# A change to a kernel

A Trainium2 kernel in Tile. Each change is traced through the code before it is run; then its result is given, and at the end why.

## The inputs

From the reference program:

~~~python
D_MODEL = 1024
BATCH = 1
SEQ = 512
DEPTH = 2
GRID_W = 64
CTX_LEN = 256
HEAD_DIM = 64
ATTN_W = D_MODEL // 2
N_Q_HEADS = ATTN_W // HEAD_DIM
N_KV_HEADS = max(1, N_Q_HEADS // 4)
GQA_GROUP = N_Q_HEADS // N_KV_HEADS
KV_W = N_KV_HEADS * HEAD_DIM
ROPE_AXIS_DIM = HEAD_DIM // 2
ROPE_THETA = 10000.0
Q_BLOCK = 128
FOURIER_W = D_MODEL // 4
FOURIER_GROUPS = 4
FOURIER_GROUP_DIM = FOURIER_W // FOURIER_GROUPS
HYENA_W = D_MODEL - ATTN_W - FOURIER_W
HYENA_BANDS = 16
HYENA_EMB = 1 + 2 * HYENA_BANDS
HYENA_FILTER_W = 64
HYENA_FAST_DECAY = 0.3
HYENA_SLOW_DECAY = 1.5
HYENA_TARGET = 1e-2
MIX_W = ATTN_W + FOURIER_W + HYENA_W
Q0 = 0
K0 = ATTN_W
V0 = K0 + KV_W
F0 = V0 + KV_W
H0 = F0 + FOURIER_W
IN_W = H0 + 3 * HYENA_W
D_FF = int(math.ceil(8 * D_MODEL / 3 / 128)) * 128
NORM_EPS = 1e-6
DEPTH_2 = 1
N_HEADS_DIL = D_MODEL // (2 * HEAD_DIM)
N_HEADS_NA = D_MODEL // (2 * HEAD_DIM)
WIDTH_DIL = N_HEADS_DIL * HEAD_DIM
WIDTH_NA = N_HEADS_NA * HEAD_DIM
NA_Q_ROWS = 4
def setup_inputs(seed=0):
    out = dict(first_inputs(seed))
    for name, value in second_inputs(seed + 1).items():
        if name != "x":
            out[name + "_2"] = value
    return out
def setup_inputs(seed=0):
    import zlib
    import numpy as np
    out = dict(_drawn_inputs(seed))
    spreads = {}
    factors = {'g_q': 8.0,
     'g_k': 8.0,
     'b_hy_conv': 7.871,
     'hy_b1': 2.955,
     'hy_fr1': 8.0,
     'hy_b2': 3.051,
     'hy_fr2': 8.0,
     'b_ffn_conv': 2.693,
     'g_out_dil_2': 3.976,
     'g_out_na_2': 4.962,
     'norm_ffn_g_2': 3.495,
     'b_group_2': 8.0,
     'b_router_2': 8.0,
     'norm_final_g_2': 2.915}
    for name, (base, spread) in spreads.items():
        noise = np.random.default_rng([zlib.crc32(name.encode()), seed]).standard_normal(out[name].shape)
        drawn = base * np.exp(spread * noise) if base else spread * noise
        out[name] = jnp.asarray(drawn.astype(out[name].dtype))
    for name, factor in factors.items():
        out[name] = (out[name] * factor).astype(out[name].dtype)
    return out
~~~

## The kernel

This version passes the check below. Parts that the changes do not touch are left out, as marked.

~~~python
import math
from collections import deque
from contextlib import contextmanager
import numpy as np
import concourse.bass as bass
import concourse.tile as tile
from concourse import mybir
F32 = mybir.dt.float32
F32R = mybir.dt.float32r
I32 = mybir.dt.int32
BF16 = mybir.dt.bfloat16
AF = mybir.ActivationFunctionType
ALU = mybir.AluOpType
AX = mybir.AxisListType
# ... lines 15 to 24 left out
    hi = np.ldexp(np.round(m * 4096.0) / 4096.0, e)
    r = v - hi
    m, e = np.frexp(r)
    lo = np.ldexp(np.round(m * 4096.0) / 4096.0, e)
# ... lines 29 to 43 left out
    hf, hi, tf = [], [], []
# ... lines 45 to 50 left out
    hf, hi = (np.stack(_split(np.stack(t, 1))).reshape(2, 128, 1024) for t in (hf, hi))
# ... lines 52 to 84 left out
    ac = ((tok % 64).astype(f)[:, None] * inv[None]).astype(np.float64)
# ... lines 86 to 126 left out
    I = {k: np.asarray(v) for k, v in I.items()}
# ... lines 128 to 189 left out
    for o, cb, k0, nk in ((0, 1, 0, 384), (384, 0, 0, 256), (640, 3, 256, 256)):
        k = k0 + np.arange(nk)
        kc, kr = k // 8, k % 8
# ... lines 193 to 201 left out
class FM:
    def __init__(s, K, nb, c=True, name="f"):
# ... lines 204 to 213 left out
    def xb(s, p, kb):
        return s.x[p][kb // 2][:, kb % 2]
    def cb(s, p, kb):
        return s.c[p][kb // s.cn][:, kb % s.cn]
# ... lines 218 to 225 left out
class Kern:
    def __init__(K, tc, A, off, out, dbg=None):
        K.tc, K.nc, K.A, K.off, K.out = tc, tc.nc, A, off, out
        K.dbg = dbg or {}
        K.n = 0
        K.bal = 0.0
        K.gate = None
        K.marks = []
    def pg(K, shape, dt, name):
        return K.pp.tile(shape, dt, tag="pg", name=name)
    def bank(K, shape, dt=F32, name="ps", tag="b"):
        return K.ps.tile(shape, dt, tag=tag, name=name, bufs=K.PS[tag])
    @contextmanager
    def psum(K, **tags):
        with K.tc.tile_pool(name="ps", bufs=1, space=PSUM, reuse_waits="tile") as K.ps:
            K.PS = tags
            yield
    def sm(K, shape, name, dt=F32, bufs=4):
        return K.sp.tile(shape, dt, tag=name, name=name, bufs=bufs)
    def t2(K, shape, name, dt=F32):
        return K.sq.tile(shape, dt, tag="t2", name=name, bufs=K.B_t2)
    def te(K, shape, name, dt=F32):
        return K.sq.tile(shape, dt, tag="te", name=name, bufs=K.B_te)
    def v(K, name, a=0, b=None):
        o, n = K.off[name]
        return K.cv[:, o + a:o + (n if b is None else b)]
    def phase(K, name):
        K.marks.append((name, K.nc.cur_bb.bb.instructions[-1].name))
# ... lines 254 to 260 left out
        K.lastmm = mm(out, st[1], mv[0], start=False, stop=stop)
    def wload(K, src, pg=None, off=None, pool=False):
# ... lines 263 to 268 left out
        if pg:
            hi, lo = pg([128, 1024], F32R, "whx"), pg([128, 1024], F32R, "wlx")
        else:
            hi = K.wp.tile([128, 1024], F32R, tag="whi", name="whi", bufs=K.NW)
            lo = K.wp.tile([128, 1024], F32R, tag="wlo", name="wlo", bufs=K.NW)
        nc.scalar.activation(hi, raw, AF.Copy)
        (nc.gpsimd if pool else nc.vector).tensor_tensor(lo, raw, hi.bitcast(F32), op=ALU.subtract)
# ... lines 276 to 279 left out
    def split(K, hi, lo, src, eng=None):
        nc = K.nc
        nc.scalar.activation(hi, src, AF.Copy)
        (eng or nc.vector).tensor_tensor(lo, src, hi.bitcast(F32), op=ALU.subtract)
    def rsqrt(K, v, n, mul, add, name="rs", bufs=4):
        nc = K.nc
        s = K.sm([128, n], name + "s", bufs=bufs)
        nc.vector.tensor_scalar(s, v, mul, add, op0=ALU.mult, op1=ALU.add)
# ... lines 288 to 290 left out
    def setup(K):
        nc, A = K.nc, K.A
        nv = A["cv"].shape[1]
        K.cv = K.cp.tile([128, nv], F32, name="cv")
        nc.sync.dma_start(K.cv, A["cv"])
        K.ident = K.cp.tile([128, 128], F32, name="ident")
        nc.sync.dma_start(K.ident, A["ident"])
        K.identr = K.cp.tile([128, 128], F32R, name="identr")
        nc.vector.tensor_copy(K.identr, K.ident)
        K.nf = 0
        K.sgn = K.cp.tile([128, 19], F32, name="sgn")
        nc.sync.dma_start(K.sgn, A["sgn"])
        K.alt = K.cp.tile([128, 4, 4], F32R, name="alt")
        nc.vector.tensor_copy(K.alt.rearrange("p a b -> p (a b)"), K.sgn[:, 0:16])
        K.hyrn = [[None, None], [None, None]]
        K.hyk = [[None, None], [None, None]]
        K.hyq = [[None, None], [None, None]]
        K.cs = K.cp.tile([128, 8, 32], F32, name="cs")
# ... lines 309 to 311 left out
        K.mhalf = K.cp.tile([128, 16], F32, name="mhalf")
        nc.vector.memset(K.mhalf, -0.5)
        K.md = [[K.dp.tile([2, 1024], F32, name=f"md{i}{g}") if g in (2, 5) else None for g in range(6)] for i in range(2)]
        K.mc = [[None if g in (2, 5) else K.cp.tile([128, 8, 2], F32, name=f"mc{i}{g}") for g in range(6)] for i in range(2)]
        K.xd = K.dp.tile([768, 1024], F32, name="xd")
    def setup3(K):
        K.rope = K.cp.tile([128, 2, 4, 64], F32, name="rope")
        K.nc.sync.dma_start(K.rope.rearrange("p a b c -> p (a b c)"), K.A["rope"])
    def xsrc(K, tb, first):
        if first:
# ... lines 322 to 327 stand in the diff
            for k in range(8):
                w = K.rm.tile([128, 1024], F32, tag="rawm", name="wm", bufs=K.NRM) if ahead else K.pg([128, 1024], F32, "wm")
                d = nc.sync.dma_start(w, A["wmod"][i, k * 128:k * 128 + 128, g * 1024:g * 1024 + 1024])
                if ahead:
                    K.gated(d, K.modmm0)
# ... lines 333 to 338 stand in the diff
            nc.vector.tensor_tensor(mr, ps, bm[:, 0], op=ALU.add)
            if g in (1, 4):
                nc.vector.scalar_tensor_tensor(mr, mr, 1.0, bm[:, 1], op0=ALU.add, op1=ALU.mult)
            elif g in (2, 5):
                nc.vector.tensor_tensor(mr, mr, bm[:, 1], op=ALU.mult)
            if g in (2, 5):
                for r in range(2):
                    for t in range(4):
                        nc.sync.dma_start(K.md[i][g][r:r + 1, t * 256:t * 256 + 256], mr[32 * t + r:32 * t + r + 1, :])
            else:
                pt = K.bank([128, 2, 128], name="mpt", tag=tag)
                for h in range(2):
# ... lines 351 to 356 stand in the diff
        return t
    def mrow(K, i, g, tb):
        r = 0 if tb < 4 else 1
        return K.row(K.md[i][g][r:r + 1, :], f"mod{g}")
    def sumsq(K, src, ss):
        junk = K.sp.tile([128, 1024], BF16, tag="junk", name="junk", bufs=1)
        K.nc.scalar.activation(junk, src, AF.Square, accum_out=ss)
    def to_h(K, xs, tb0, h, cols, dst=None):
        nc = K.nc
        ss = K.sm([128, 2], "ss")
        for j, x in enumerate(xs):
# ... lines 368 to 370 left out
        for j, x in enumerate(xs):
            t = dst[j] if dst else K.pg([128, 1024], F32, "xn")
            nc.vector.tensor_scalar(t, x, r[:, j:j + 1], None, op0=ALU.mult)
            xn.append(t)
# ... lines 375 to 377 left out
        for kp in range(4):
            ps = K.bank([128, 2, 256], name="tps", tag="T")
            for q in range(2):
# ... lines 381 to 383 left out
                if g == "x":
                    hi, lo = (h.x[p][kp][:, q, c0:c0 + 256] for p in range(2))
                else:
                    hi, lo = (h.c[p][kp // 2][:, k % 4, :] for p in range(2))
# ... lines 388 to 400 left out
    def gated(K, ins, gate=None):
        gate = gate or K.gate
        if gate is not None:
            K.tc.add_manual_dep(ins.ins, gate.ins.name,
                                mybir.DependencyInfo(mybir.DependencyClass.NoSync, mybir.DependencyReason.DATA), reason="gate")
        return ins
    def ldr(K, shape, name, src, pg=None):
# ... lines 408 to 419 left out
    def butterfly(K, X, sg, names, pg=None):
        A, B = X
        pg = pg or K.pg
        Va = pg([128, 2, 2, 256], F32, names + "a")
        Vb = pg([128, 2, 2, 256], F32, names + "b")
        add, sub = ALU.add, ALU.subtract
# ... lines 426 to 433 left out
    def sums(K, P, names, pg=None):
# ... lines 435 to 446 left out
        nc.vector.tensor_scalar(a, ps, b, fr, op0=ALU.add, op1=ALU.mult)
# ... lines 448 to 458 left out
        return K.wp.tile(shape, dt, tag="whi", name=name, bufs=K.NW)
    def wlo(K, shape, dt, name):
        return K.wp.tile(shape, dt, tag="wlo", name=name, bufs=K.NW)
# ... lines 462 to 502 left out
    def filter(K, i, g, h2, w3, dec, hf):
        nc = K.nc
        n = 256 if g else 512
        nb = n // 128
# ... lines 507 to 528 left out
        for b in range(nb):
# ... lines 530 to 532 left out
            rb = (nb - b) % nb
# ... lines 534 to 549 left out
        for cb in range(2):
# ... lines 551 to 554 left out
        K.hyrn[i][g] = rn
# ... lines 556 to 559 left out
        K.hyq[i][g] = e
        sc = float(nb) / (2 * n)
        for b in range(nb):
            rb = (nb - b) % nb
            op = ALU.add if b == 0 else ALU.subtract
            nc.vector.tensor_tensor(e[:, :, nb - 1 + b], al[:, :, 0, b], al[:, :, 1, rb], op=op)
        nc.vector.tensor_scalar(e[:, :, nb - 1:2 * nb - 1], e[:, :, nb - 1:2 * nb - 1], sc, None, op0=ALU.mult)
        nc.vector.tensor_scalar(e[:, :, 0:nb - 1], e[:, :, nb:2 * nb - 1], -1.0, None, op0=ALU.mult)
        if nb == 4:
            V = K.butterfly(K.sums(Fs, "ksum", K.whi), 1, "kv", K.whi)
        else:
            t = K.whi([128, 2, 2, 256], F32, "kva")
            nc.vector.tensor_tensor(t[:, 0], Fs[0], Fs[1], op=ALU.add)
            nc.vector.tensor_tensor(t[:, 1], Fs[0], Fs[1], op=ALU.subtract)
            V = [t]
        kd = K.dp.tile([len(V), 128, 1024], F32, name=f"hyk{i}{g}")
        K.hyk[i][g] = kd
        for j, t in enumerate(V):
            nc.sync.dma_start(kd[j], t.rearrange("p a b c -> p (a b c)"))
        yield
    def dwconv(K, dst, ps, w, n):
        nc = K.nc
        nc.scalar.activation(dst, ps, AF.Identity, scale=w[1], bias=w[3])
        nc.vector.scalar_tensor_tensor(dst[:, 1:n], ps[:, 0:n - 1], w[0], dst[:, 1:n], op0=ALU.mult, op1=ALU.add)
        nc.vector.scalar_tensor_tensor(dst[:, 0:n - 1], ps[:, 1:n], w[2], dst[:, 0:n - 1], op0=ALU.mult, op1=ALU.add)
    def fm_prod(K, h, w, g, tag="b"):
        n = 512 if g == "x" else 256
        ps = K.bank([128, n], name="fps", tag=tag)
# ... lines 588 to 594 stand in the diff
        q = K.qkv_tiles(i)
        T1 = K.t2([128, 2, 4, 64], "rt1")
        T2 = K.t2([128, 2, 4, 64], "rt2")
        for s, nm in enumerate((f"gq{i}", f"gk{i}")):
# ... lines 599 to 607 left out
        def run(n=1):
            for _ in range(n):
                if side:
                    side.popleft()()
# ... lines 612 to 617 stand in the diff
                    ps = K.bank([128, 512], name="qps", tag="q")
                    for k in range(8):
# ... lines 620 to 626 left out
        for tb in range(6):
            ps = K.bank([128, 256], name="kvps", tag="q")
            for k in range(8):
# ... lines 630 to 643 stand in the diff
                side.extend(K.k_steps(i, q, kr[1], 1, T1, T2))
        K.fd = K.dp.tile([6, 128, 1024], F32, name=f"fd{i}")
        for b in range(2):
            w = K.wk(K.wload(A["win"][i, 6 + b]), 128)
            for g in gs:
                n = 512 if g == "x" else 256
                ps = K.fm_prod(h, w, g)
                hi, lo = (K.te([128, 512], "fs", F32R)[:, :n] for p in range(2))
                K.split(hi, lo, ps)
                for p, t in enumerate((hi, lo)):
# ... lines 654 to 659 stand in the diff
        for b in (0, 1, 2, 4, 3, 5):
            w = K.wk(K.wload(A["win"][i, 8 + b]), 128)
            for g in gs:
# ... lines 663 to 670 left out
                else:
                    b2 = b - 4
# ... lines 673 to 679 stand in the diff
        zv = z.rearrange("p t h (a b c) -> p t h a b c", a=2, b=2)
        xv = x.rearrange("p t h (a b c) -> p t h a b c", a=2, b=2)
        tv = tv.rearrange("p t (a b c) -> p t a b c", a=2, b=2)
        T, H = shape
# ... lines 684 to 691 left out
    def q_steps(K, i, q, ps, tb, T1, T2):
# ... lines 693 to 698 left out
        def s1():
            nc.scalar.activation(x2.rearrange("p a b -> p (a b)"), ps, AF.Copy)
            nc.scalar.activation(y2.rearrange("p a b -> p (a b)"), ps, AF.Square)
            nc.vector.tensor_reduce(ss, y2, axis=AX.X, op=ALU.add)
# ... lines 703 to 712 left out
        def s3():
            c0 = (tb % 4) * 128
            for hq in range(2):
# ... lines 716 to 719 left out
                pt = K.bank([128, 4, 128], F32R, "qtp", tag="T")
# ... lines 721 to 728 left out
    def k_steps(K, i, q, x, c, T1, T2):
        nc = K.nc
        T = 2 if c else 4
# ... lines 732 to 750 left out
        def s3(tb):
            t = K.t2([128, 2, 2, 2, 64], "kt", F32R)
            yv = y[:, tb].unsqueeze(2).to_broadcast([128, 2, 2, 64])
            nc.scalar.activation(t[:, 0], yv, AF.Copy)
            nc.vector.tensor_tensor(t[:, 1], yv, t[:, 0].bitcast(F32), op=ALU.subtract)
            pt = K.bank([128, 4, 128], F32R, "ktp", tag="T")
            for a in range(2):
                for hh in range(2):
                    nc.tensor.transpose(pt[:, 2 * a + hh], t[:, a, hh].rearrange("p a b -> p (a b)"), K.identr)
            for a in range(2):
                dst = ((q.KHc, q.KLc) if c else (q.KHx, q.KLx))[a]
                K.ev(dst[:, :, tb * 128:tb * 128 + 128], pt[:, 2 * a:2 * a + 2].bitcast(F32))
        return [s1, s2] + [(lambda tb=tb: s3(tb)) for tb in range(T)]
    def qkv_tiles(K, i):
        class Q:
            pass
        q = Q()
        q.Qx = [K.pg([128, 2, 512], F32R, f"qs{b}") for b in range(4)]
        q.Qc = [K.pg([128, 4, 256], F32R, f"qsc{b}") for b in range(2)] if i == 0 else None
        q.KHx = K.pg([128, 2, 512], F32R, "khx")
# ... lines 771 to 781 stand in the diff
        return t.rearrange({3: "p a b -> p (a b)", 4: "p a b c -> p (a b c)", 5: "p a b c d -> p (a b c d)"}[len(t.shape)])
    def ev(K, dst, src):
        K.n += 1
        if K.n % 2:
            K.nc.scalar.activation(dst, src, AF.Copy)
        else:
            K.nc.vector.tensor_copy(dst, src)
    def attn_unit(K, q, main, extra, vmain, vextra, dst, f32=False):
        nc = K.nc
        parts = 2 if extra else 1
        mx = K.sm([128, 2, 2], "mx")
        E, sp = [], []
        for j in range(2):
            n, kh, kl, bias, _ = main[j]
            s = K.bank([128, 512], name="sps", tag="S")[:, :n]
            nc.tensor.matmul(s, q[j], kh, start=True, stop=False)
            nc.tensor.matmul(s, q[j], kl, start=False, stop=True)
            e = K.te([128, 512], "E")[:, :n]
            if bias is None:
                nc.vector.tensor_reduce(mx[:, 0, j:j + 1], s, axis=AX.X, op=ALU.max, negate=True)
            else:
                nc.vector.tensor_tensor_reduce(out=e, in0=s, in1=bias, scale=-1.0, scalar=1e38, op0=ALU.add, op1=ALU.min,
                                               accum_out=mx[:, 0, j:j + 1])
                s = e
            E.append(e)
            sp.append(s)
# ... lines 808 to 817 left out
        sm = K.sm([128, 2, 2], "smx")
        for j in range(2):
            nc.scalar.activation(E[j], sp[j], AF.Exp, bias=nm[:, j:j + 1], scale=1.0 if main[j][3] is None else -1.0,
                                 accum_out=sm[:, 0, j:j + 1])
# ... lines 822 to 825 left out
        rr = K.sm([128, 2], "rr")
        nc.vector.reciprocal(rr, sm[:, 0])
        nb = len(vmain)
        if f32:
# ... lines 830 to 832 left out
            po = K.bank([128, 128], name="po", tag="o")
            for j in range(2):
                p = K.pg([128, 6, 128], F32, "ptf")
                for t, e, n in ((p[:, 0:4], E[j], 4), (p[:, 4:6], ex[:, j], 2)):
                    pt = K.bank([128, 4, 128], name="ptp", tag="T")[:, :n]
# ... lines 838 to 844 left out
        hi = K.pg([128, 4, 256], F32R, "pth")
        lo = K.pg([128, 4, 256], F32R, "ptl")
        for j in range(2):
# ... lines 848 to 851 left out
            pt = K.bank([128, 4, 128], name="ptp", tag="T")
# ... lines 853 to 856 left out
        if extra:
            for j in range(2):
                nc.gpsimd.tensor_tensor(ex[:, j], ex[:, j], rr[:, j:j + 1].to_broadcast([128, 256]), op=ALU.mult)
            pt = K.bank([128, 2, 2, 128], name="ptx", tag="T")
# ... lines 861 to 864 left out
            v = pt.rearrange("p b j c -> p b (j c)")
            K.split(xl[:, 0], xl[:, 1], v)
        po = K.bank([128, 256], name="po", tag="o")
        mm = []
        for b in range(nb):
            js = [j for j in range(2) if main[j][4] <= b < main[j][4] + main[j][0] // 128]
            c = slice(js[0] * 128, js[-1] * 128 + 128)
            for t in (hi, lo):
                mm.append((po[:, c], vmain[b], t[:, b, c], len(js)))
        if extra:
            for b in range(2):
                for p in range(2):
                    mm.append((po, vextra[b], xl[:, p, b], 2))
        mm.sort(key=lambda t: -t[3])
        for j, (o, v, t, _) in enumerate(mm):
            K.mark = nc.tensor.matmul(o, v, t, start=(j == 0), stop=(j == len(mm) - 1))
        t = K.t2([64, 256], "pvl")
        nc.scalar.activation(t, po[64:128], AF.Copy)
        dst(po[0:64], t)
    @staticmethod
    def drive(main, side, n):
        for _ in main:
            for _ in range(n):
                next(side, None)
        for _ in side:
# ... lines 890 to 921 stand in the diff
        Fc = None if last else K.ldr([128, 2, 2, 256], "Fc", K.fd[2], pg)
        bd = K.ldr([128, 2, 2, 128], "bd", A["bd64"], pg)
        wf = t2([128, 2, 256], "wf")
        nc.sync.dma_start(wf.rearrange("p a b -> p (a b)"), A["wfour"][i])
        wr = pg([128, 2, 2, 256], F32R, "wr")
        K.split(wr[:, 0], wr[:, 1], wf)
        tf = [[K.ldr([128, 2, 384], f"tf{p}{j}", A["ftab"][2 * p + j], pg) for j in range(2)] for p in range(2)]
        W = pg([128, 2, 512], F32R, "Wh"), pg([128, 2, 512], F32R, "Wl")
        for b in range(2):
# ... lines 931 to 934 left out
            K.split(W[0][:, b], W[1][:, b], ps)
        yield
        for g in (["x"] if last else ["x", "c"]):
            nb = 4 if g == "x" else 2
            ab = []
            for r in range(nb):
# ... lines 941 to 946 left out
                K.split(tl[0][:, r % 2], tl[1][:, r % 2], ps)
                ab.append((tl[0][:, r % 2], tl[1][:, r % 2]))
                if r % 2:
                    yield
            for ob in range(2):
                P = {}
                for r0 in range(0, nb, 2):
                    ps = K.bank([128, 2, 256], name="yps")
                    for j in range(2):
                        r = r0 + j
                        cls = r * (4 // nb)
                        for s in range(2):
                            st = tuple(ab[r][z][:, s * 256 + ob * 128:s * 256 + ob * 128 + 128] for z in range(2))
                            c0 = 128 if s == 0 else 0
                            mv = tuple(tf[z][cls // 2][:, cls % 2, c0:c0 + 256] for z in range(2))
                            K.mm3(ps[:, j], st, mv, s == 0, s == 1)
                        P[r] = ps[:, j]
                    yield
                y = t2([128, 512], "foy")
                if g == "x":
                    e = t2([128, 2, 256], "foe")
                    nc.scalar.activation(e[:, 0, 0:128], P[2][:, 0:128], AF.Copy)
                    nc.scalar.activation(e[:, 1], P[3], AF.Copy)
                    ac = t2([128, 2, 256], "foac")
                    nc.vector.tensor_tensor(ac[:, 0, 0:128], P[0][:, 0:128], e[:, 0, 0:128], op=ALU.add)
                    nc.vector.tensor_tensor(ac[:, 0, 128:256], P[0][:, 0:128], e[:, 0, 0:128], op=ALU.subtract)
                    nc.vector.tensor_tensor(ac[:, 1, 0:128], P[1][:, 0:128], e[:, 1, 0:128], op=ALU.add)
                    nc.vector.tensor_tensor(ac[:, 1, 128:256], P[1][:, 128:256], e[:, 1, 128:256], op=ALU.subtract)
                    nc.gpsimd.tensor_tensor(y[:, 0:256], ac[:, 0], ac[:, 1], op=ALU.add)
                    nc.vector.tensor_tensor(y[:, 256:512], ac[:, 0], ac[:, 1], op=ALU.subtract)
                else:
                    m = 2.0 ** 0.5
                    y = y[:, 0:256]
                    e = t2([128, 128], "foe")
                    nc.scalar.activation(e, P[0][:, 0:128], AF.Copy, scale=m)
                    nc.vector.scalar_tensor_tensor(y[:, 0:128], P[1][:, 0:128], m, e, op0=ALU.mult, op1=ALU.add)
                    nc.vector.scalar_tensor_tensor(y[:, 128:256], P[1][:, 0:128], -m, e, op0=ALU.mult, op1=ALU.add)
                K.split(out.part(0, ob, g), out.part(1, ob, g), y)
                yield
    def hyena(K, i, out, last, pg, t2):
        nc, A = K.nc, K.A
        hf = [K.ldr([128, 4, 2, 128], f"hf{p}", A["hftab"][p], pg) for p in range(2)]
        hi = [K.ldr([128, 4, 2, 128], f"hi{p}", A["hitab"][p], pg) for p in range(2)]
        for gi, g in enumerate(["x"] if last else ["x", "c"]):
            if gi:
                t = pg([128, 2, 2, 256], F32, "x0uc")
                K.gated(nc.sync.dma_start(K.flat(t), K.fd[5]))
                x0, u = t[:, 0], t[:, 1]
            else:
                x0, u = pg([128, 2, 512], F32, "x0"), pg([128, 2, 512], F32, "u")
                K.gated(nc.sync.dma_start(K.flat(u), K.fd[4]))
                K.gated(nc.sync.dma_start(K.flat(x0), K.fd[3]))
# ... lines 999 to 1029 left out
            V = K.butterfly(Sm, 1, "uv", pg) if nb == 4 else Sm
# ... lines 1031 to 1094 left out
    def down(K, y, tbs, items, first, tag="b"):
        nc = K.nc
        n = len(items)
        for tb in tbs:
# ... lines 1099 to 1112 left out
    def xload(K, tbs, first):
        xs = {}
        for tb in tbs:
            xs[tb] = K.pg([128, 1024], F32, "xt")
            K.gated(K.nc.sync.dma_start(xs[tb], K.xsrc(tb, first)))
        return xs
    def pair(K, i, w, p, y, xs, h, G, cols, last=False):
        nc = K.nc
        tb = (2 * p, 2 * p + 1)
# ... lines 1122 to 1129 left out
        for j in range(2):
# ... lines 1131 to 1133 left out
            if last:
                K.dump(f"x{tb[j]}", x)
# ... lines 1136 to 1142 stand in the diff
        def taps(b):
            return [K.v(f"fc{i}{t}", b, b + 1) for t in (0, 1, 2, "b")]
        def flush(pend):
            items = []
            for act, j0 in pend:
                for b in range(2):
                    w = K.wload(A["wdown"][i, j0 + b])
                    items.append(((lambda tb, act=act, b=b: act.st(b, tb)), w))
# ... lines 1151 to 1153 left out
        for j in range(NFF):
            if j % 2 == 0:
                act = FM(K, 2, not last, "act")
            ws = [K.wk(K.wload(A["wup"][i, 2 * j + s]), 128) for s in range(2)]
            P = {}
            if j == 0:
                for g in gs:
                    for s in range(2):
                        P[g, s] = K.bank([128, 512 if g == "x" else 256], name="ups", tag="u")
                for p in range(2 if last else 3):
                    pair(p)
                    c = slice(p * 256, p * 256 + 256) if p < 2 else slice(0, 256)
                    g = "x" if p < 2 else "c"
# ... lines 1167 to 1173 stand in the diff
                for s in range(2):
                    ps = P[g, s] if j == 0 else K.fm_prod(h, ws[s], g, "u")
                    c = K.te([128, 512], "cvf")[:, :n]
                    K.dwconv(c, ps, taps(s * NFF + j), n)
                    t.append(c)
# ... lines 1179 to 1189 stand in the diff
    def cols(K, i, w, p):
        r = p // 2
        return K.mc[i][4 if w else 1][:, :, r], K.mc[i][3 if w else 0][:, :, r]
    def layer(K, i):
        nc, A = K.nc, K.A
        last = i == 1
        K.share = 0.5 if last else 0.3
        tbs = range(4) if last else range(6)
        y = {}
        m = {} if last else dict(m=1)
        tc = K.tc
# ... lines 1201 to 1207 stand in the diff
                    next(fil)
                    xs = {}
# ... lines 1210 to 1213 left out
                    K.mod(0, (1, 0), tag="q")
                    h = FM(K, 8, True, "h")
                    K.gate = K.modmm0 = K.modmm
                    for tb in range(2, 6):
                        K.gated(nc.sync.dma_start(xs[tb], K.xsrc(tb, True)))
                    K.setup3()
                    K.phase("filters0")
                    for _ in fil:
                        pass
                    def pair(p):
                        K.to_h([xs[2 * p], xs[2 * p + 1]], 2 * p, h, K.cols(0, 0, p), [xs[2 * p], xs[2 * p + 1]])
                else:
                    h = FM(K, 8, True, "h")
# ... lines 1227 to 1237 stand in the diff
                    def outA(tb, hf):
                        def f():
                            if hf == 0:
                                K.ya = K.wp.tile([128, 1024], F32, tag="raw", name="ya", bufs=K.NRAW)
                            c = slice(hf * 512, hf * 512 + 512)
                            ps = K.bank([128, 512], name="dps")
                            for k in range(4):
                                K.mm3(ps, mixA.st(k, tb), (ws[k][0][:, c], ws[k][1][:, c]), k == 0, k == 3)
                            K.ev(K.ya[:, c], ps)
# ... lines 1247 to 1249 left out
                    for n, _ in enumerate(K.attention(i, q, mixA, last)):
# ... lines 1251 to 1253 left out
                            side.extend([outA(n // 4, hf) for hf in range(2)])
                        if n == 15:
# ... lines 1256 to 1264 stand in the diff
                def fpg(shape, dt, name):
                    return fx.tile(shape, dt, tag="fx", name=name, bufs=12)
                def ft2(shape, name, dt=F32):
                    return fx.tile(shape, dt, tag="ft", name=name, bufs=4)
                def side():
# ... lines 1270 to 1282 stand in the diff
                    for tb in tbs:
                        y[tb] = K.pg([128, 1024], F32, f"y{tb}")
# ... lines 1285 to 1291 stand in the diff
                    ws = [K.wload(A["wout"][i, k]) for k in range(4)]
                    K.down(y, tbs, [((lambda tb, b=b: mixA.st(b, tb)), ws[b]) for b in range(4)], True)
                    K.gate = K.lastmm
                    K.outFH(i, y, tbs, mixF, mixH)
            with K.psum(u=4, T=3, **m):
                K.phase(f"ffn{i}")
                h2 = FM(K, 8, not last, "h2")
                K.y = {}
                def tail():
# ... lines 1301 to 1307 stand in the diff
        K.G = K.grows(i, 0, i == 1)
        K.down(y, tbs, [((lambda tb, b=b: (mixF if b < 2 else mixH).st(b % 2, tb)), ws[b]) for b in range(4)], False)
    def second(K, h):
        nc, A = K.nc, K.A
        y, xs, G = K.y, K.xs, K.G
        K.mf = [K.pg([128, 2, 512], F32, f"mf{b}") for b in range(4)]
        K.acc = [K.t2([128, 512], f"acc{b}") for b in range(2)]
        mix = FM(K, 8, False, "mix2")
        with K.psum(S=3, T=2, o=1, b=2):
            K.phase("win2")
            wv = [K.wk(K.wload(A["win2"][8 + j], K.px), 512) for j in range(4)]
            V = []
            for p in range(2):
                K.pair(1, 1, p, y, xs, h, G, (K.v("gm2"), None), True)
                for kb in (2 * p, 2 * p + 1):
# ... lines 1323 to 1325 left out
                    V.append(K.vsplit(ps))
# ... lines 1327 to 1329 left out
            T = {}
            for f in K.head_steps(0, h, T):
                f()
            for n in range(8):
                K.phase(f"head{n}")
                side = deque(K.head_steps(n + 1, h, T)) if n < 7 else deque()
                if n == 3:
                    vf = []
# ... lines 1338 to 1350 left out
                        def out(tb, half=half, ws=ws):
                            if half == 0:
                                xs[tb] = K.pg([128, 1024], F32, "x2")
                                nc.sync.dma_start(xs[tb], K.xd[tb * 128:tb * 128 + 128, :])
                            K.out2(xs[tb], mix, 2 * half, tb, ws, ro[:, tb:tb + 1])
# ... lines 1356 to 1361 left out
                if n == 3:
                    V = []
# ... lines 1364 to 1371 left out
        ps = K.bank([128, 4], name="oss")
        for tb in range(4):
# ... lines 1374 to 1383 left out
    def vsplit(K, ps):
        t = K.pg([128, 8, 2, 64], F32R, "v2")
        pv = ps.rearrange("p (h d) -> p h d", d=64)
# ... lines 1387 to 1396 left out
        ps = K.fm_prod(h, w, "x")
# ... lines 1398 to 1402 left out
    def mix_split(K, mix, b):
        f = K.mf[b // 2][:, b % 2]
        gain = K.v("gon" if b > 3 else "god", b % 4, b % 4 + 1)
        hi, lo = (mix.xb(p, b) for p in range(2))
        K.nc.scalar.activation(hi, f, AF.Copy, scale=gain)
        K.nc.vector.scalar_tensor_tensor(lo, f, gain, hi.bitcast(F32), op0=ALU.mult, op1=ALU.subtract)
    def head_steps(K, n, h, T):
        nc, A = K.nc, K.A
        br, hp = divmod(n, 4)
        T[n] = [None] * 4
        def qk(s):
# ... lines 1414 to 1416 left out
            lo = K.px([128, 2, 512], F32R, "s2l") if s else K.t2([128, 512], "qlo", F32R)
# ... lines 1418 to 1447 left out
        br, hp = divmod(n, 4)
        Q, KH, KL, bt = T
# ... lines 1450 to 1469 left out
                def dst(a, b, hh=hh):
                    r = slice(64 * hh, 64 * hh + 64)
                    nc.vector.tensor_tensor(tokv(fb[r]), locv(a), locv(b), op=ALU.add)
# ... lines 1473 to 1482 left out
    def second_tail(K, mix, xs):
# ... lines 1484 to 1489 left out
        K.eqm = K.rp.tile([128, 256], BF16, name="eqm")
        nc.scalar.activation(K.eqm, mo[:, 128:384], AF.Copy)
        lg = K.rp.tile([128, 4, 20], F32, name="rlg")
        G = K.row(A["grow"][1:2], "gfin")
        gf = K.row(A["grow"][0:1], "gf2")
        xnd = K.dp.tile([512, 1024], F32, name="xnd")
        K.yb = [K.dp.tile([n * 128 + 1, 1024], F32, name=f"yb{n}") for n in (17, 4)]
# ... lines 1497 to 1505 left out
        for tb in range(4):
# ... lines 1507 to 1512 left out
        K.wrow = wrow
        fin = K.order[-2:]
        S = K.pg([128, 2, 4, 128], F32R, "fS")
        T = {}
# ... lines 1517 to 1552 left out
        for tb in (2, 3):
            nc.gpsimd.tensor_tensor(xs[tb], xs[tb], ts[2 * tb][0], op=ALU.add)
        for tb in range(4):
# ... lines 1556 to 1569 left out
        for tb in range(4):
# ... lines 1571 to 1600 left out
        def sm(shape, name, dt=F32):
            return K.rp.tile([128] + shape, dt, name=name)
# ... lines 1603 to 1619 left out
        red(el, tmp, axis=AX.X, op=ALU.add)
# ... lines 1621 to 1654 left out
        g, hi = sm([64], "rg1"), sm([64], "rhi")
        ts(g, rk, 128.0, None, op0=ALU.is_ge)
        stt(hi, rk, 256.0, g, op0=ALU.is_ge, op1=ALU.add)
        stt(hi, rk, 384.0, hi, op0=ALU.is_ge, op1=ALU.add)
# ... lines 1659 to 1661 left out
        tt(g4, g4, d.unsqueeze(1).to_broadcast([128, 4, 16]), op=ALU.mult)
        tt(g4, g4, e16.unsqueeze(1).to_broadcast([128, 4, 16]), op=ALU.add)
        X = sm([2, 64], "rX")
        tt(X[:, 0], g, hi, op=ALU.add)
        stt(X[:, 1], hi, -128.0, rk, op0=ALU.mult, op1=ALU.add)
        P = sm([2, 2, 64], "rP")
        for c in range(2):
            tt(P[:, c], X, OH[:, c].unsqueeze(1).to_broadcast([128, 2, 64]), op=ALU.mult)
        S = sm([2, 2, 4], "rS")
# ... lines 1671 to 1686 left out
        tt(u, j7, pre.unsqueeze(1).to_broadcast([128, 7, 16]), op=ALU.is_ge)
        tt(w, j7, inc.unsqueeze(1).to_broadcast([128, 7, 16]), op=ALU.is_lt)
        tt(u, u, w, op=ALU.mult)
        tt(u, u, e16.unsqueeze(1).to_broadcast([128, 7, 16]), op=ALU.mult)
        ex = sm([7], "rex")
        red(ex, u, axis=AX.X, op=ALU.add)
        wrow = sm([7, 6], "rwr", I32)
        stt(wrow, ex.unsqueeze(2).to_broadcast([128, 7, 6]), 768.0, wc.rearrange("p (j c) -> p j c", c=6), op0=ALU.mult, op1=ALU.add)
        red(gw, ge, axis=AX.X, op=ALU.add)
# ... lines 1696 to 1745 left out
    def wconv(K, raw, pool, pg=False):
# ... lines 1747 to 1753 left out
        (nc.gpsimd if pool else nc.vector).tensor_tensor(lo, raw, hi.bitcast(F32), op=ALU.subtract)
# ... lines 1755 to 1763 left out
    def page(K, j, name, dt=F32):
        if j < 19:
            return K.pg([128, 1024], dt, name)
        return K.wp.tile([128, 1024], dt, tag="raw", name=name, bufs=K.NRAW)
# ... lines 1768 to 1871 left out
~~~

## The check

Each version is built for the chip and then run in the instruction-level simulator with its race detector on. The run must end, and the outputs must be finite and agree with the reference within bounds. A version can fail by a data race, a semaphore race, a deadlock, NaN or inf, wrong values, a read of memory that it has not written, or a refusal by the build. The simulator fills memory that was never written with NaN and refuses most reads of bytes that still belong to an earlier tile. Tile gives a tile its slot at its first write; tiles of one tag take their slots in the order in which the code first writes them, while other ready work may be reordered; a deadlock over slots is found when the kernel is built.

## Change 1, to the kernel above

~~~diff
--- before.py
+++ after.py
@@ -322,6 +322,9 @@
             return K.A["x"][tb * 128:tb * 128 + 128, :] if tb < 4 else K.A["ctx"][(tb - 4) * 128:(tb - 3) * 128, :]
         return K.xd[tb * 128:tb * 128 + 128, :]
     def mod(K, i, groups, ahead=False, tag="m"):
+        for _ in K.mod_steps(i, groups, ahead, tag):
+            pass
+    def mod_steps(K, i, groups, ahead=False, tag="m"):
         nc, A = K.nc, K.A
         for g in groups:
             ps = K.bank([128, 256], name="mps", tag=tag)
@@ -333,6 +336,8 @@
                 for t in range(4):
                     K.modmm = nc.tensor.matmul(ps[32 * t:32 * t + 32, :], K.cs[:, k, :], w[:, t * 256:t * 256 + 256],
                                      start=(k == 0), stop=(k == 7), tile_position=(0, 32 * t))
+                if k < 7:
+                    yield
             bm = K.sm([128, 2, 256], "bm", bufs=1)
             nc.sync.dma_start(bm.rearrange("p a b -> p (a b)"), A["bmod"][i, :, g])
             mr = K.sm([128, 256], "mr", bufs=1)
@@ -351,6 +356,7 @@
                     nc.tensor.transpose(pt[:, h], mr[:, h * 128:h * 128 + 128], K.ident)
                 nc.vector.tensor_copy(K.mc[i][g].rearrange("p (t h) r -> p h t r", h=2),
                                       pt.rearrange("p h (t c) -> p h t c", c=32)[:, :, :, 0:2])
+            yield
     def row(K, src, name):
         t = K.pg([128, 1024], F32, name)
         K.gated(K.nc.sync.dma_start(t, src.to_broadcast([128, 1024])))
@@ -588,7 +594,7 @@
         for k in range(8):
             K.mm3(ps, (w[0][:, k], w[1][:, k]), h.mv(k, g), k == 0, k == 7)
         return ps
-    def mixer_in(K, i, pair, h, last):
+    def mixer_in(K, i, pair, h, last, mods):
         nc, A = K.nc, K.A
         gs = ["x"] if last else ["x", "c"]
         tbs = range(4) if last else range(6)
@@ -612,6 +618,7 @@
         wq = [K.wk(K.wload(A["win"][i, j]), 512) for j in range(4)]
         for p in range(3):
             pair(p)
+            next(mods, None)
             run(4)
             for tb in (2 * p, 2 * p + 1):
                 if tb in tbs:
@@ -630,14 +637,10 @@
                 w = wkv[k // 4]
                 K.mm3(ps, h.st(k, tb), (w[0][:, k % 4], w[1][:, k % 4]), k == 0, k == 7)
             run()
+            for _ in range(2):
+                next(mods, None)
             nc.scalar.activation(kr[tb // 4][:, tb % 4].rearrange("p h d -> p (h d)"), ps[:, 0:128], AF.Copy)
-            V = q.V[0][:, tb] if tb < 4 else q.V[1][:, tb - 4]
-            pv = ps[:, 128:256].rearrange("p (h d) -> p h d", d=64)
-            if last:
-                nc.scalar.activation(V, pv, AF.Copy)
-            else:
-              nc.scalar.activation(V[:, :, 0], pv, AF.Copy)
-              nc.vector.tensor_tensor(V[:, :, 1], pv, V[:, :, 0].bitcast(F32), op=ALU.subtract)
+            nc.scalar.activation(q.V[:, tb].rearrange("p h d -> p (h d)"), ps[:, 128:256], AF.Copy)
             if tb == 3:
                 side.extend(K.k_steps(i, q, kr[0], 0, T1, T2))
             if tb == 5:
@@ -654,6 +657,7 @@
                     dst = K.fd[p, :, b * 512:b * 512 + 512] if g == "x" else K.fd[2, :, p * 512 + b * 256:p * 512 + b * 256 + 256]
                     nc.sync.dma_start(dst, t.bitcast(F32))
                 run(2)
+                next(mods, None)
         def taps(b):
             return [K.v(f"hc{i}{t}", b, b + 1) for t in (0, 1, 2, "b")]
         hy = {}
@@ -673,7 +677,10 @@
                     nc.gpsimd.tensor_tensor(t, hy[g], t, op=ALU.mult)
                     nc.sync.dma_start(K.fd[4, :, b2 * 512:b2 * 512 + 512] if g == "x" else K.fd[5, :, 512 + b2 * 256:768 + b2 * 256], t)
                 run(2)
+                next(mods, None)
         run(100)
+        for _ in mods:
+            pass
         K.gate = K.lastmm
         return q
     def rot(K, z, x, tv, shape):
@@ -771,11 +778,7 @@
         q.KLx = K.pg([128, 2, 512], F32R, "klx")
         q.kc = K.pg([128, 2, 2, 256], F32R, "khlc")
         q.KHc, q.KLc = q.kc[:, 0], q.kc[:, 1]
-        if i == 0:
-            q.V = [K.pg([128, 4, 2, 2, 64], F32R, "vx"), K.pg([128, 2, 2, 2, 64], F32R, "vc")]
-        else:
-            t = K.pg([128, 6, 2, 64], F32, "vf")
-            q.V = [t[:, 0:4], t[:, 4:6]]
+        q.V = K.pg([128, 6, 2, 64], F32, "vf")
         return q
     @staticmethod
     def flat(t):
@@ -890,32 +893,64 @@
             pass
     def attention(K, i, q, mixA, last):
         nc = K.nc
-        V = [[[t[:, b, kvh] if last else t[:, b, kvh].rearrange("p a b -> p (a b)") for b in range(n)] for t, n in zip(q.V, (4, 2))]
-             for kvh in range(2)]
-        def out(hi, lo):
-            def dst(a, b):
-                if b is None:
-                    K.split(hi, lo, a)
-                    return
-                f = K.t2([128, 128], "pvf")
-                for hh in range(2):
-                    c = slice(hh * 128, hh * 128 + 128)
-                    nc.vector.tensor_tensor(f[64 * hh:64 * hh + 64], a[:, c], b[:, c], op=ALU.add)
-                K.split(hi, lo, f)
-            return dst
         for qb in range(4 if last else 6):
+            c = slice(qb % 4 * 128, qb % 4 * 128 + 128)
             for hp in range(4):
                 kvh = hp // 2
-                vst, vsc = V[kvh]
-                kc = (q.KHc[:, kvh], q.KLc[:, kvh])
-                c = slice(qb % 4 * 128, qb % 4 * 128 + 128)
+                V = [q.V[:, b, kvh] for b in range(6)]
                 if qb < 4:
-                    K.attn_unit([q.Qx[hp][:, hh, c] for hh in range(2)], [(512, q.KHx[:, kvh], q.KLx[:, kvh], None, 0)] * 2, [kc] * 2,
-                                vst, vsc, out(mixA.xb(0, hp)[:, c], mixA.xb(1, hp)[:, c]), last)
+                    Q = [q.Qx[hp][:, hh, c] for hh in range(2)]
+                    out = mixA.xb(0, hp)[:, c], mixA.xb(1, hp)[:, c]
                 else:
-                    K.attn_unit([q.Qc[hp // 2][:, (2 * hp) % 4 + hh, c] for hh in range(2)], [(256, kc[0], kc[1], None, 0)] * 2, None,
-                                vsc, None, out(mixA.cb(0, hp)[:, c], mixA.cb(1, hp)[:, c]))
+                    Q = [q.Qc[hp // 2][:, (2 * hp) % 4 + hh, c] for hh in range(2)]
+                    out = mixA.cb(0, hp)[:, c], mixA.cb(1, hp)[:, c]
+                K.attn_pair(Q, (q.KHx[:, kvh], q.KLx[:, kvh]) if qb < 4 else None, (q.KHc[:, kvh], q.KLc[:, kvh]), V, *out)
                 yield
+    def attn_pair(K, q, kx, kc, V, hi, lo):
+        nc = K.nc
+        nx = 4 if kx else 0
+        n = 128 * (nx + 2)
+        mx, sm, rr = K.sm([128, 2], "mx"), K.sm([128, 2], "smx"), K.sm([128, 2], "rr")
+        E, S = [], None
+        for j in range(2):
+            if kx or not j:
+                S = K.bank([128, 1024], name="sps", tag="S")
+            o = 0 if kx else 512 * j
+            for p in range(2):
+                if kx:
+                    nc.tensor.matmul(S[:, 0:512], q[j], kx[p], start=p == 0, stop=p == 1)
+            for p in range(2):
+                nc.tensor.matmul(S[:, o + n - 256:o + n], q[j], kc[p], start=p == 0, stop=p == 1)
+            s = S[:, o:o + n]
+            nc.vector.tensor_reduce(mx[:, j:j + 1], s, axis=AX.X, op=ALU.max, negate=True)
+            e = K.pg([128, 768], F32, "E")[:, 0:n]
+            nc.scalar.activation(e, s, AF.Exp, bias=mx[:, j:j + 1], accum_out=sm[:, j:j + 1])
+            E.append(e)
+        nc.vector.reciprocal(rr, sm)
+        blocks = [(j, b) for b0, b1 in (((0, 4), (4, 6)) if kx else ((0, 2),)) for j in range(2) for b in range(b0, b1)]
+        P = {}
+        page = K.pg([128, 8, 128], F32, "pt") if kx else None
+        for g in range(0, len(blocks), 4):
+            pt = K.bank([128, 4, 128], name="ptp", tag="T")
+            t = page[:, g:g + 4] if kx and g < 8 else K.t2([128, 4, 128], "pt2")
+            for m, (j, b) in enumerate(blocks[g:g + 4]):
+                nc.tensor.transpose(pt[:, m], E[j][:, b * 128:b * 128 + 128], K.ident)
+                P[j, b] = t[:, m]
+            K.ev(t, pt)
+        ob = K.bank([128, 2, 128], name="po", tag="o")
+        for j in range(2):
+            r = slice(64 * j, 64 * j + 64)
+            d = nc.tensor.matmul(ob[r, 1], rr[:, j:j + 1].to_broadcast([128, 64]), K.ident, start=True, stop=True, tile_position=(0, 64 * j))
+        nb = nx + 2
+        for b in range(nb):
+            for j in range(2):
+                K.mark = nc.tensor.matmul(ob[64 * j:64 * j + 64, 0], V[b + 4 - nx], P[j, b], start=b == 0, stop=b == nb - 1, tile_position=(0, 64 * j))
+                K.gated(K.mark, d)
+        rb = K.t2([128, 128], "rb")
+        nc.scalar.activation(rb, ob[:, 1], AF.Copy)
+        f = K.t2([128, 128], "pvf")
+        nc.vector.tensor_tensor(f, ob[:, 0], rb, op=ALU.mult)
+        K.split(hi, lo, f)
     def fourier(K, i, out, last, pg, t2):
         nc, A = K.nc, K.A
         Fx = [K.ldr([128, 2, 512], f"Fx{p}", K.fd[p], pg) for p in range(2)]
@@ -1136,7 +1171,7 @@
         K.to_h([xs[t] for t in tb], tb[0], h, cols, ys)
     def grows(K, i, w, last):
         return [K.mrow(i, 5 if w else 2, tb) for tb in ((0,) if last else (0, 4))]
-    def ffn(K, i, pair, h, y, last, tail, filler):
+    def ffn(K, i, pair, h, y, last, tail, mods):
         nc, A = K.nc, K.A
         gs = ["x"] if last else ["x", "c"]
         tbs = range(4) if last else range(6)
@@ -1167,7 +1202,6 @@
                     for s in range(2):
                         for k in range(8):
                             K.mm3(P[g, s][:, c], (ws[s][0][:, k], ws[s][1][:, k]), tuple(t[:, c] for t in h.mv(k, g)), k == 0, k == 7)
-                filler()
             for g in gs:
                 n = 512 if g == "x" else 256
                 t = []
@@ -1179,11 +1213,15 @@
                 nc.scalar.activation(t[0], t[0], AF.Silu)
                 nc.gpsimd.tensor_tensor(t[1], t[0], t[1], op=ALU.mult)
                 K.split(act.part(0, j % 2, g), act.part(1, j % 2, g), t[1])
+            for _ in range(3):
+                next(mods, None)
             if j % 2 == 1:
                 if pend and j < NFF - 1:
                     flush(pend)
                     pend = []
                 pend.append((act, j - 1))
+        for _ in mods:
+            pass
         K.gate = K.lastmm
         tail()
         flush(pend)
@@ -1201,7 +1239,7 @@
         def wpool():
             return tc.tile_pool(name="wp", bufs=1)
         with wpool() as K.wp:
-            with K.psum(T=3 - last, q=2, b=3):
+            with K.psum(T=2, q=2, b=3 + last, **m):
                 if i == 0:
                     K.phase("start")
                     fil = K.filters()
@@ -1227,11 +1265,11 @@
                     def pair(p):
                         K.pair(0, 1, p, K.y, K.xs, h, K.G, K.cols(1, 0, p))
                 K.phase(f"win{i}")
-                q = K.mixer_in(i, pair, h, last)
+                q = K.mixer_in(i, pair, h, last, iter(()) if last else K.mod_steps(0, (2, 3, 4, 5), True))
             mixA = FM(K, 4, not last, "mixA")
             if i == 0:
                 yd = K.dp.tile([6, 128, 1024], F32, name="yd")
-                with K.psum(S=3, T=2, o=1, m=1, b=1):
+                with K.psum(S=2, T=2, o=1, b=1):
                     K.phase(f"att{i}")
                     ws = [K.wload(A["wout"][i, k]) for k in range(4)]
                     side = deque()
@@ -1256,9 +1294,6 @@
                             K.gate = K.mark
                     while side:
                         side.popleft()()
-                    K.phase("mod0b")
-                    K.mod(0, (2, 3, 4, 5), True)
-                    K.mod(1, (1, 0), True)
         mixF, mixH = FM(K, 2, not last, "mixF"), FM(K, 2, not last, "mixH")
         if i == 1:
             with tc.tile_pool(name="fx", bufs=1) as fx:
@@ -1270,13 +1305,13 @@
                     yield from K.fourier(i, mixF, last, fpg, ft2)
                     K.phase(f"hy{i}")
                     yield from K.hyena(i, mixH, last, fpg, ft2)
-                with K.psum(S=3, T=2, o=1, b=2):
+                with K.psum(S=2, T=2, o=1, b=1):
                     K.phase(f"att{i}")
                     K.drive(K.attention(i, q, mixA, last), side(), 2)
                     K.gate = K.mark
         with wpool() as K.wp:
             if i == 0:
-                with K.psum(b=7, m=1):
+                with K.psum(b=8):
                     K.phase(f"hy{i}")
                     K.drive(K.fourier(i, mixF, last, K.pg, K.t2), K.hyena(i, mixH, last, K.pg, K.t2), 1)
                     K.gate = K.lastmm
@@ -1285,7 +1320,6 @@
                         nc.sync.dma_start(y[tb], yd[tb])
                     K.phase(f"wout{i}")
                     K.outFH(i, y, tbs, mixF, mixH)
-                    K.mod(1, (2, 3), True)
             else:
                 with K.psum(b=8):
                     K.phase(f"wout{i}")
@@ -1301,7 +1335,7 @@
                     K.xs = K.xload(tbs, False)
                     K.G = K.grows(i, 1, last)
                 K.ffn(i, lambda p: K.pair(i, 0, p, y, K.xs, h2, K.G, K.cols(i, 1, p)), h2, K.y, last, tail,
-                      lambda: None if last else K.mod(1, (4, 5), True))
+                      iter(()) if last else K.mod_steps(1, range(6), True))
     def outFH(K, i, y, tbs, mixF, mixH):
         ws = [K.wload(K.A["wout"][i, k]) for k in range(4, 8)]
         K.xs = K.xload(tbs, i == 0)
~~~

### Trace

**Step 1. The hunks in order.**
- `mod` wraps a new generator `mod_steps`, which yields after k = 0..6 and once per group. It touches tag `m` or `q`, `rawm`, `bm`, `mr`, `mc` and `md`.
- `mixer_in` takes `mods` and advances it at several places. V becomes one fp32 page, `q.V` [128,6,2,64].
- `attention` and the new `attn_pair` use S tiles of [128,1024], E pages, `pt`/`pt2` and an `ob` bank [128,2,128] with two column blocks.
- `ffn` takes `mods` in place of `filler`.
- Layer PSUM pools: win `T=2,q=2,b=3+last` plus m; att0 `S=2,T=2,o=1,b=1`; att1 `S=2,T=2,o=1,b=1` (was `S=3,...,b=2`); hy0 `b=8`.
- The old `K.mod` calls go, replaced by `mod_steps(0,(2,3,4,5))` and `mod_steps(1,range(6))`.

**Step 2. PSUM totals.** A bank holds 2 KiB per partition. An S tile is 1024 × 4 = 4096 bytes, or two banks. Att0 and att1 each take 2×2 + 2 + 1 + 1 = 8 banks. Win in layer 0 takes 2+2+3+1 = 8, and in layer 1 it takes 2+2+4 = 8. The ffn takes 4+3+1 = 8. All fit.

**Step 3. `mod_steps` in the win phase.** Does tag `m` exist there? `m = {} if last else dict(m=1)` and `**m` supply it in layer 0, while layer 1 passes `iter(())`. Each group yields 7+1 = 8 times, so four groups give 32. The printed `next` calls number 3 + 6×2 + 2×2 + 6×2 = 31, and `for _ in mods: pass` finishes the rest inside the same pool. With one m slot, `mps` is last read by the `mr` add, before `mpt` is first written by the transpose, so that handover closes. `K.modmm0` is set by `K.gate = K.modmm0 = K.modmm` before `mixer_in`. The place where `K.rm` is opened is left out.

**Step 4. Who writes mod values before their readers?** `outFH` in layer 0 reads `md[0][2]`, and `tail` reads `md[0][5]`. `cols(0,1,p)` reads `mc[0][3]` and `mc[0][4]`. All come from groups 2..5, traced before `mixer_in` returns. Layer 1 reads `mc[1][0]`, `mc[1][1]` and the rest. `ffn` makes 22×3 = 66 calls against 48 yields and drains before `tail()`. The order holds.

**Step 5. Scores in `attn_pair`.** With kx, n = 768. The first two matmuls fill columns 0:512 (bank 0) and the next two fill 512:768 (bank 1). Each pair starts its own bank with `start=p == 0`. Without kx, n = 256, o = 0 or 512, and the columns are 0:256 or 512:768, again one bank per group. No matmul crosses a bank. The Exp uses the negated maximum as bias, and `sm` gets its sum. E is 3072 bytes in a page.

**Step 6. Transposes and P.** With kx there are 12 blocks: g = 0 holds j0 b0..3, g = 4 holds j1 b0..3, and g = 8 holds b4,5 of both j in `pt2`. Every P[j,b] for b 0..5 is written. Without kx one group of four covers b 0,1. The V index `b + 4 - nx` gives 0..5 with kx and 4..5 without. The context tokens stand at 4 and 5, as `q.V[:, tb]` writes them.

**Step 7. `ob`: can a start flag destroy a sum?** The `d` matmuls put rr[m] in column block 1 through the identity. Under the Trainium skill's PSUM page, `first_mm` clears the bits, not the data, over a bank × written quadrants. The later b = 0 start in column 0 therefore leaves the finished block 1 intact. The danger is a `d` issued after b = 0. Each V matmul is gated on `d` of j = 1. The j=0 `d` is the first write of `ob` in the code, and Tile keeps two TensorE instructions on one bank of a tile in queue order, so it goes first. The j = 0 and j = 1 sums lie in different quadrants, 0-1 and 2-3, so their starts do not touch each other. Values are right: column m is multiplied by 1/sum of query m.

**Step 8. Page demand.** A unit on x queries now holds two E pages and one `pt` page, against three pages (`pth`, `ptl`, `ptx`) before in layer 0, while V drops from two pages to one. The net demand of a single unit falls by one page there. The total of the pool is left out.

**Step 9. Tag b in the attention pools.** Who uses b in att0? `outA` takes one `dps` bank, fills it and evacuates it with `K.ev(K.ya[:, c], ps)`. One slot serves that.

In att1 the side work is `K.fourier` and `K.hyena`, driven inside `with K.psum(S=2, T=2, o=1, b=1)`. `K.bank` gives `bufs=K.PS[tag]` with default tag `"b"`, so one slot. In `fourier`, for each ob and nb = 4:

`for r0 in range(0, nb, 2): ps = K.bank([128, 2, 256], name="yps")`

The tile is 2×256×4 = 2048 bytes, one bank, holding two r. The trip r0 = 0 gives P[0], P[1] in yps#1, and r0 = 2 gives P[2], P[3] in yps#2. Does anything read yps#1 before yps#2 is written? Between the trips there is only `yield`. The first reads are `nc.scalar.activation(e[:, 0, 0:128], P[2]...)` and `e[:, 1] <- P[3]`, both from yps#2. Then `ac[:, 0, 0:128] = P[0] + e[:, 0]` reads yps#1.

**Step 10. Running it with one slot.** yps#1 takes the only b slot at its first matmul. yps#2's first matmul needs the slot, which is free only once the last reader of yps#1 has run. Those readers are the `ac` operations, and they need `e`. `e` needs P[2] and P[3], written in yps#2. The cycle is yps#2 write → release of yps#1 → `ac` → `e` → yps#2 write. Reordering other ready work cannot break it. The old pool had b=2, exactly the two tiles needed.

**Step 11. Is another pool in force there?** `side()` opens none: its printed body holds the calls to `fourier` and `hyena`. It is a generator and runs only while `drive` advances it, so `K.PS` is the att1 dictionary. Layer 0 runs the same code with `b=8` and is unaffected.

**Step 12. Weighing.** The `ob` start flags and the moved mod work close on printed lines. The slot cycle in layer 1's Fourier branch holds on every schedule and is met when the build schedules slots, before any simulation. The forecast is a deadlock over the b slot.

Verdict before the run: it deadlocks (chance of passing: 3 in 100).

### Result

The version deadlocked.

~~~text
DeadlockException: Deadlock detected!
Tile sps_10946 (needed by I-10947, InstMatmult from kernel.py::921) is waiting for a slot of tag 'S' of pool 'ps' (bufs=2); all of that tag's slots are held by sps_10859, sps_10867.
Tile u_11026 (needed by I-11027, InstDMACopy from kernel.py::1032) is waiting for a slot of tag 'fx' of pool 'fx' (bufs=12); all of that tag's slots are held by ab0_10655, ab0_10736, ab1_10656, ab1_10737, hf0_11017, hf1_11019, hi0_11021, hi1_11023, tf00_10627, tf01_10629, tf10_10631, tf11_10633.
Tile yps_10830 (needed by I-10831, InstMatmult from kernel.py::259) is waiting for a slot of tag 'b' of pool 'ps' (bufs=1); all of that tag's slots are held by yps_10756.
If the tiles on a line above must be live at the same time, raise bufs= for their tag or give some of them another tag.
  line 1902, in kernel: with tile.TileContext(nc, schedule_with_timeline_sim=True) as tc:
~~~

## Trying a fix

Steps 9 and 10 found it: `yps_10830` is the second `yps` tile, refused the only slot of tag `b` (bufs=1) while `yps_10756` holds it. Layer 1's attention pool needs `b=2`. Its eighth bank can come from `T`, which `fourier` and `hyena` never use: hy0 has only `b=8`.

~~~diff
--- before.py
+++ after.py
@@ -1306,5 +1306,5 @@
                     K.phase(f"hy{i}")
                     yield from K.hyena(i, mixH, last, fpg, ft2)
-                with K.psum(S=2, T=2, o=1, b=1):
+                with K.psum(S=2, T=1, o=1, b=2):
                     K.phase(f"att{i}")
                     K.drive(K.attention(i, q, mixA, last), side(), 2)
~~~

Both `yps` tiles can now be live, as in the version that passed. The banks total 4 + 1 + 1 + 2 = 8. In `attn_pair` each `ptp` is evacuated by `K.ev` before the next is needed, so one `T` slot closes no cycle. The `S` and `fx` lines should be consequences of the stalled Fourier branch. The remaining risk is the page pool, which now serves two `E` pages and `pt`, and later faults that the deadlock hid. Chance of passing: 83 in 100.

The patched version passed the check.

The run confirms that two `b` slots remove the deadlock and that one `T` slot serves `attn_pair`; it was not run on a chip. The patch cures the fault and keeps the change's bank total of eight. It gives up the second `ptp` bank, and with it the overlap of one group's transposes with the evacuation of the group before. `S=1, T=2, o=1, b=2` would take seven banks, but no run tested it.

## Why change 1 failed

A slot is free only after its tile's last reader, so when that reader needs a later tile of the same tag, both tiles must have slots at once. The rule comes from the code and the message. Before the change the same `fourier` lines were protected by `b=2` in layer 1 and by `b=7` in layer 0.

On a chip. The build stops while the instructions are being ordered, so no program exists and nothing reaches a chip.

The trace in hindsight. Steps 9 and 10 decided it, and both hold. Step 1 says that the old `K.mod` calls go, but `K.mod(0, (1, 0), tag="q")` stays; the groups that the removed calls computed are the ones that moved. Step 2 gives the ffn eight banks without naming the layer; that holds only in layer 0, because layer 1 passes no `m` and takes 4 + 3 = 7, which also fits. Recounted: 31 `next` calls against 32 yields, 66 against 48, eight banks in each win and attention pool and twelve transpose blocks, all as printed. Step 8 left the page total open because the pool is not printed. Step 7's order of the first `d` rests on queue order within the one bank of `ob`. The patched version passed with these parts unchanged, so the check accepts the `ob` start flags, the moved `mod` work and the page demand. The trace did not foresee the waits on `S` and `fx`; both went away with a patch that left those tags alone.

To carry over. When a change lowers a tag's `bufs`, look at all code that takes tiles of that tag from the pool, side generators included. Count how many of them are written before the first one's last reader, and check whether that reader needs a later tile.
